# A change to a kernel

A Trainium2 kernel in raw Bass. Each change is traced through the code before it is run; then its result is given, and at the end why.

## The inputs

From the reference program:

~~~python
D_MODEL = 1024
BATCH = 1
SEQ = 256
DEPTH = 2
N_EVEN = (DEPTH + 1) // 2
N_ODD = DEPTH // 2
HEAD_DIM = 64
CONV_W = 3
A_W = D_MODEL // 2
B_W = D_MODEL - A_W
POOL_WINDOWS = (2, 4, 8, 16)
N_POOL = len(POOL_WINDOWS)
POOL_G = B_W // N_POOL
EV_IN_W = 3 * A_W + B_W
MIX_W = A_W + B_W
H_FOX = D_MODEL // (2 * HEAD_DIM)
H_MOBA = D_MODEL // (2 * HEAD_DIM)
H_ATT = H_FOX + H_MOBA
ATT_W = H_ATT * HEAD_DIM
OD_IN_W = 3 * ATT_W + H_FOX
ATTN_SCALE = HEAD_DIM ** -0.5
FOX_Q_BLOCK = 128
MOBA_BLOCK = 256
MOBA_TOPK = 3
MOBA_Q_CHUNK = 32
T5_BUCKETS = 32
T5_MAX_DIST = 128
FORGET_BIAS_INIT = 2.0
D_FF = 2816
RMS_EPS = 1e-6
DEPTH_2 = 1
N_SB_HEADS = 8
N_DIFF_HEADS = 4
N_DIFF_MAPS = 2 * N_DIFF_HEADS
SB_WIDTH = N_SB_HEADS * HEAD_DIM
DIFF_V_DIM = 2 * HEAD_DIM
DIFF_WIDTH = N_DIFF_HEADS * DIFF_V_DIM
DIFF_QK_WIDTH = N_DIFF_MAPS * HEAD_DIM
MIX_WIDTH = SB_WIDTH + DIFF_WIDTH
IN_PROJ_WIDTH = 3 * SB_WIDTH + 2 * DIFF_QK_WIDTH + DIFF_WIDTH
CONV_WIDTH = 3
PLE_DIM = 256
def setup_inputs(seed=0):
    out = dict(first_inputs(seed))
    for name, value in second_inputs(seed + 1).items():
        if name != "x":
            out[name + "_2"] = value
    return out
def setup_inputs(seed=0):
    import zlib
    import numpy as np
    out = dict(_drawn_inputs(seed))
    spreads = {}
    factors = {'ffn_conv_b': 5.917,
     'lambda_q1_2': 6.802,
     'lambda_k1_2': 5.757,
     'lambda_q2_2': 171.904,
     'g_subln_2': 2.678,
     'conv_b_2': 4.535,
     'g_ple_2': 24.791,
     'lambda_k2_2': 64.0}
    for name, (base, spread) in spreads.items():
        noise = np.random.default_rng([zlib.crc32(name.encode()), seed]).standard_normal(out[name].shape)
        drawn = base * np.exp(spread * noise) if base else spread * noise
        out[name] = jnp.asarray(drawn.astype(out[name].dtype))
    for name, factor in factors.items():
        out[name] = (out[name] * factor).astype(out[name].dtype)
    return out
~~~

## The kernel

This version passes the check below. Parts that the changes do not touch are left out, as marked.

~~~python
import math
from contextlib import ExitStack
import concourse.bass as bass
import numpy as np
from concourse import mybir
P = 128
SEQ = 256
D = 1024
DC = D // P
FF = 2816
FC = FF // P
HALF = FC // 2
HD = 64
HEADS = 8
PAIRS = 8
PLE = 256 // P
RING = 4
SLOT = HALF * P
SPAN = 3 * P
# ... lines 20 to 22 left out
BUCKETS = 32
TABLE = 512
ROWS = 2 * HEADS + 2
POOLS = 4
# ... lines 27 to 29 left out
LAMBDA_INIT = 0.8 - 0.6 * math.exp(0.0)
PHASES = [("even_in", 4, DC), ("even_out", 2, DC), ("up0", 11, DC), ("down0", 4, HALF),
          ("qkv0", 6, DC), ("out0", 2, DC), ("up1", 11, DC), ("down1", 4, HALF),
# ... lines 33 to 39 stand in the diff
           ("taps0", TAPS * FC), ("bias0", FC), ("taps1", TAPS * FC), ("bias1", FC),
           ("taps2", TAPS * 2 * FC), ("bias2", 2 * FC), ("subln", 1), ("lambdas", 4), ("gate_bias", 1), ("mid", DC)]
MID = 4
# ... lines 43 to 46 left out
def build_program(nc, streams, x_in, p_in, vectors_in, pool_in, gate_in, rel_in, onehot_in, count_in, out):
    f32, f32r = mybir.dt.float32, mybir.dt.float32r
    ALU, ACT, AX = mybir.AluOpType, mybir.ActivationFunctionType, mybir.AxisListType
# ... lines 50 to 73 left out
        return name, i + (base[name] + 1)
    EARLY_UNITS = 3
    early_units = [(base[name] + 1, s) for name in ("out0", "out1") for s in range(EARLY_UNITS)]
# ... lines 77 to 82 stand in the diff
    table_dram = nc.dram_tensor("table_dram", (ROWS, TABLE), f32, kind="Internal").ap()
    toeplitz_dram = nc.dram_tensor("toeplitz_dram", (ROWS, P, SEQ), f32, kind="Internal").ap()
    with ExitStack() as ctx:
        def sb(name, shape, dt=f32):
            return ctx.enter_context(nc.sbuf_tensor(name, shape, dt))
        def sem(name):
            return ctx.enter_context(nc.semaphore(name))
        h = sb("h", [P, DC, SEQ])
        xs = sb("xs", [P, DC, 2, SEQ], f32r)
        ys = sb("ys", [P, FC, 2, SEQ], f32r)
        ps = sb("ps", [P, PLE, 2, SEQ], f32r)
# ... lines 94 to 99 left out
        rstd = sb("rstd", [P, SEQ])
        acc = sb("acc", [P, SEQ])
# ... lines 102 to 106 left out
        ident = sb("ident", [P, P])
        ones = sb("ones", [P, P])
        neg_tri = sb("neg_tri", [P, P])
        neg_ones = sb("neg_ones", [P, P])
        ident_r = sb("ident_r", [P, P], f32r)
        not_past_r = sb("not_past_r", [P, P], f32r)
        sel = sb("sel", [P, HEADS, P], f32r)
        fcum = sb("fcum", [P, SEQ])
        neg_fcum = sb("neg_fcum", [P, 2, SEQ], f32r)
        row_max = sb("row_max", [P, 2, 4])
        row_sum = sb("row_sum", [P, 2, 4])
        row_inv = sb("row_inv", [P, 2, 4])
        row_forget = sb("row_forget", [P, 2, HEADS])
        diff = sb("diff", [P, 4, SEQ])
        lam = sb("lam", [P, 8])
        eps = sb("eps", [P, 1])
        PAD = 16
        early = qkv[:, :, :].rearrange("p c t -> p (c t)")
        counts = early[:, 0:POOLS * PAD].rearrange("p (g t) -> p g t", g=POOLS)
        pool_w = early[:, 1024:1024 + POOLS * P].rearrange("p (g d) -> p g d", g=POOLS)
        p_raw = early[:, 1536:1536 + PLE * SEQ].rearrange("p (c t) -> p c t", c=PLE)
        onehot = early[0:BUCKETS + 1, 2048:2048 + TABLE]
        rel = early[0:BUCKETS + 1, 2560:2560 + ROWS]
        table = early[0:ROWS, 3072:3072 + TABLE]
        not_past = early[:, 3584:3584 + P]
        sel_raw = early[:, 4096:4096 + HEADS * P].rearrange("p (a b) -> p a b", a=HEADS)
        def slot(n, a, b):
            return work[:, n, a:b]
        def two(n, width):
            return work[:, n, 0:2 * width].rearrange("p (c t) -> p c t", c=2)
# ... lines 137 to 139 left out
        root = slot(4, 512, 768)
        mid_sum = slot(3, 512, 768)
# ... lines 142 to 149 stand in the diff
        ple_z, ple_s, ple_t = halves(0), halves(1), halves(2)
        scores_sb = [halves(0), halves(1)]
# ... lines 152 to 156 left out
        first_squares = work[:, 0:3, :].rearrange("p a b -> p (a b)")[:, 0:DC * SEQ].rearrange("p (c t) -> p c t", c=DC)
        psum = ctx.enter_context(nc.psum_tensor("psum", [P, 8, 512], f32))
        proj, aux = psum[:, 0:RING, :], psum[:, RING:2 * RING, :]
# ... lines 160 to 164 left out
        gate_bank, forget_bank = psum[0:HEADS, 7, SEQ:2 * SEQ], psum[:, 7, SEQ:SEQ + 2 * HEADS]
        EARLY = QKV_BANKS
# ... lines 167 to 172 stand in the diff
            bank = (2 if n % 2 == 0 else RING) + parity
            return psum[:, bank:bank + 1, 0:SEQ]
        mid_square = aux[:, 0:2, 0:SEQ]
# ... lines 176 to 179 left out
        pool_landed = sem("pool_landed")
# ... lines 181 to 183 left out
        units_done = sem("units_done")
        bank_read = sem("bank_read")
# ... lines 186 to 188 left out
        square_used = sem("square_used")
        stat_ready = sem("stat_ready")
        root_ready = sem("root_ready")
        mid_mean = sem("mid_mean")
        mid_root = sem("mid_root")
        yh_ready = sem("yh_ready")
        ys_ready = sem("ys_ready")
# ... lines 196 to 200 left out
        pool_step = sem("pool_step")
        dve_step = sem("dve_step")
# ... lines 203 to 208 stand in the diff
        gated = sem("gated")
        value_ready = sem("value_ready")
        inner_ready = sem("inner_ready")
        table_sum = sem("table_sum")
        table_ready = sem("table_ready")
        table_out = sem("table_out")
        toeplitz_out = sem("toeplitz_out")
        bias_landed = sem("bias_landed")
        lam_prod = sem("lam_prod")
        lam_sum = sem("lam_sum")
        lam_exp = sem("lam_exp")
        fgate_sum = sem("fgate_sum")
        fgate_in = sem("fgate_in")
        fgate_log = sem("fgate_log")
        f_sums = sem("f_sums")
        f_turned = sem("f_turned")
# ... lines 225 to 259 left out
        def column(name, m):
            if isinstance(m, int):
                return vec[:, COLUMN[name] + m:COLUMN[name] + m + 1]
            return vec[:, ds(m + COLUMN[name], 1)]
        def each_quad(engine, first, end, body, steps=None, per_quad=0):
# ... lines 265 to 290 left out
        def _(sp):
# ... lines 292 to 304 left out
            for tile, source in ((counts, count_in), (pool_w, pool_in)):
                sp.dma_start(tile, source).then_inc(pool_landed, 16)
            for name, quads, _ in PHASES:
# ... lines 308 to 312 left out
                if name == "even_in":
                    load_quad(1)
                    for tile, source in ((p_raw, p_in), (onehot, onehot_in), (rel, rel_in), (gate_w[:, :, :], gate_in)):
                        sp.dma_start(tile, source).then_inc(consts_landed, 16)
# ... lines 317 to 327 left out
        def _(pool):
            steps = Steps(pool, pool_step)
            def split_phase(name, first, end):
                tiles = tiles_of[name]
                def split_quad(i):
                    q = i + base[name]
                    for s in pool_slots(name, q):
                        pool.wait_ge(hi_ready, q * RING + s + 1)
                        high, low = split_weights(q, s, tiles * P)
                        nc.gpsimd.tensor_tensor(low, raw[:, s, 0:tiles * P], high.bitcast(f32), ALU.subtract)\
                          .then_inc(lo_ready[s], 1)
                if name in ("out0", "out1"):
                    for i in range(first, end):
                        split_quad(i)
                else:
                    each_quad(pool, first, end, split_quad)
# ... lines 344 to 349 stand in the diff
            nc.gpsimd.memset(neg_tri[:, :], -1.0)
            nc.gpsimd.memset(ident[:, :], 0.0)
            steps(nc.gpsimd.memset(sel_raw, 0.0))
            split_phase("even_in", 1, 2)
# ... lines 354 to 363 stand in the diff
                    split_phase(name, 0, 1)
                if others:
                    split_phase(name, 1, quads)
            pool.wait_ge(gained, POOL_OUT)
            pool.wait_ge(last_scale, 1)
            for m in range(POOL_OUT):
                nc.gpsimd.tensor_tensor(h[:, m, :], h[:, m, :], rstd[:, :], ALU.mult).then_inc(pool_out_ready, 1)
        @block.scalar
        def _(act):
            steps = Steps(act, act_step)
            def round_unit(q, s, tiles):
                act.wait_ge(raw_landed[s], (q + 1) * 16)
                if not isinstance(q, int) or q >= 1 and (q, s) not in early_units:
                    act.wait_ge(units_done, q * RING + s - 3)
                nc.scalar.activation(split_weights(q, s, tiles * P)[0], raw[:, s, 0:tiles * P], ACT.Copy).then_inc(hi_ready, 1)
            def round_ahead(name, i, s):
                target, q = ahead(name, i, s)
                if target:
                    round_unit(q, s, tiles_of[target])
# ... lines 383 to 386 left out
            def wait_square(n, m):
                act.wait_ge(square_used, m + (DC * n - 1))
            def square_chunk(n, m, parity):
                nc.scalar.activation(squares(n, parity), h[:, ds(m, 1), :], ACT.Square).then_inc(square_ready, 1)
            def norm_chunk(n, m, parity):
                wait_square(n, m)
                nc.scalar.activation(xs[:, ds(m, 1), 0, :], h[:, ds(m, 1), :], ACT.Identity,
                                     scale=column(VECTORS[n][0], m)).then_inc(xh_ready, 1)
# ... lines 395 to 397 left out
            def norm_root(n):
                nc.scalar.preload_act_table(ACT.Sqrt)
                act.wait_ge(stat_ready, n + 1)
                if n == MID:
                    act.wait_ge(mid_mean, 1)
                    nc.scalar.activation(root, mid_sum, ACT.Sqrt).then_inc(root_ready, 1)
                    nc.scalar.activation(mid_rms, stat, ACT.Sqrt, bias=eps[:, :], scale=1.0 / D).then_inc(mid_root, 1)
                else:
                    nc.scalar.activation(root, stat, ACT.Sqrt, bias=eps[:, :], scale=1.0 / D).then_inc(root_ready, 1)
            nc.scalar.preload_act_table(ACT.Identity)
            act.wait_ge(vectors_landed, 16)
            for n in range(4):
# ... lines 410 to 412 left out
                for m in (2 * n, 2 * n + 1):
                    nc.scalar.activation(xs[:, m, 0, :], h[:, m, :], ACT.Identity, scale=column("mix0", m)).then_inc(xh_ready, 1)
                if n == 0:
                    round_unit(0, 0, DC)
# ... lines 417 to 422 stand in the diff
                act.wait_ge(consts_landed, 4 * 16)
                nc.scalar.activation(gate_s[:, 0, :, :], gate_w[:, :, :], ACT.Copy)
                nc.scalar.activation(ps[:, :, 0, :], p_raw, ACT.Copy).then_inc(ph_ready, 1)
                act.wait_ge(lam_sum, 1)
                nc.scalar.activation(lam[:, 2:4], aux[:, 1, 0:2], ACT.Exp).then_inc(lam_exp, 1)
# ... lines 428 to 439 stand in the diff
            act.dma_start(table_dram, table).then_inc(table_out, 16)
            def residual_out(name, n):
                def body(i):
                    for s in range(RING):
                        final = final_unit(name, i, s)
                        if not final and not is_early(name, i, s):
                            round_ahead(name, i, s)
                        act.wait_ge(bank_read, (i + base[name]) * RING + s + 1)
                        norm_chunk(n, i * RING + s, s % 2)
                        if final:
                            round_ahead(name, i, s)
                phase(name, body)
            def residual_down(name, n):
                def body(i):
                    for s in range(RING):
# ... lines 455 to 457 left out
                        if s >= 2:
                            act.wait_ge(bank_read, (i + base[name]) * RING + 2 * (s - 1))
# ... lines 460 to 463 left out
            def up(name, layer, func, chunks, both):
                taps, bias_name = f"taps{layer}", f"bias{layer}"
                def last_tap(target, padded, chunk):
                    nc.scalar.activation(target, padded[:, 2:2 + SEQ], ACT.Identity, bias=column(bias_name, chunk),
                                         scale=column(taps, chunk + 2 * chunks)).then_inc(conv_begun, 1)
                def round_product(p, c):
                    act.wait_ge(inner_ready, p + (layer * FC + 1))
                    nc.scalar.activation(ys[:, ds(p, 1), 0, :], up_a[:, c:c + 1, :], ACT.Copy).then_inc(yh_ready, 1)
                def body(i):
                    q = i + base[name]
                    begins = isinstance(i, int) and i == 0
                    for c in range(2):
# ... lines 476 to 479 left out
                        act.wait_ge(bank_read, q * RING + 2 * c + 1)
# ... lines 481 to 486 left out
                        if both:
                            act.wait_ge(bank_read, q * RING + 2 * c + 2)
# ... lines 489 to 494 left out
            def attention(layer, name, out_name):
# ... lines 496 to 513 left out
                def copy_turned(n):
# ... lines 515 to 524 left out
                    source = stick_values if order[n][0] == "stick" else turned_banks[:, :, SPAN:SPAN + P]
                    nc.scalar.activation(qkv[:, 3 * n + 2, :].rearrange("p (b d) -> p b d", b=2), source, ACT.Copy)\
                      .then_inc(turned_read, 1)
                def round_out(n):
# ... lines 529 to 533 left out
                    if n >= 2:
                        act.wait_ge(ys_ready, ys_base["att1"] + n - 1)
                    nc.scalar.activation(diff_o[n % 2], out_bank, ACT.Copy)
                    nc.scalar.activation(diff_sq, out_bank, ACT.Square).then_inc(diff_copied, 1)
                def diff_root(n):
                    act.wait_ge(diff_mean, n + 1)
                    steps(nc.scalar.activation(diff_r, diff_x, ACT.Ln))
                    nc.scalar.activation(diff_r, diff_r, ACT.Exp, scale=-0.5).then_inc(diff_guess, 1)
# ... lines 542 to 591 left out
            nc.scalar.activation(sel[:, :, :], sel_raw, ACT.Copy).then_inc(masks_rounded, 1)
# ... lines 593 to 615 left out
            for i in range(quads_of["ple"]):
                for s in range(RING):
# ... lines 618 to 626 left out
                    nc.scalar.activation(h[:, m, :], h[:, m, :], ACT.Identity, scale=column("final", m)).then_inc(gained, 1)
        @block.vector
        def _(dve):
            steps = Steps(dve, dve_step)
            def split_unit(q, s, tiles):
                dve.wait_ge(hi_ready, q * RING + s + 1)
                high, low = split_weights(q, s, tiles * P)
                nc.vector.tensor_tensor(low, raw[:, s, 0:tiles * P], high.bitcast(f32), ALU.subtract).then_inc(lo_ready[s], 1)
            def split_ahead(name, i, s):
                target, q = ahead(name, i, s)
                if target and s not in pool_slots(target, q):
                    split_unit(q, s, tiles_of[target])
# ... lines 639 to 642 left out
            def norm_low(n, m):
                dve.wait_ge(xh_ready, m + (DC * n + 1))
                nc.vector.scalar_tensor_tensor(xs[:, ds(m, 1), 1, :], h[:, ds(m, 1), :], column(VECTORS[n][0], m),
                                               xs[:, ds(m, 1), 0, :].bitcast(f32), ALU.mult, ALU.subtract).then_inc(xl_ready, 1)
            def add_square(n, m, parity):
                dve.wait_ge(square_ready, m + (DC * n + 1))
                dve.wait_ge(square_used, m + DC * n)
                if n == MID:
                    nc.vector.tensor_tensor(mid_acc[:, :], mid_acc[:, :], mid_square[:, parity, :], ALU.add)
                nc.vector.tensor_tensor(acc[:, :], acc[:, :], squares(n, parity)[:, 0, :], ALU.add).then_inc(square_used, 1)
            def norm_scale(n):
                if n == MID:
                    dve.wait_ge(stat_ready, n + 1)
                    steps(nc.vector.tensor_scalar(mid_sum, stat, EPS / D, EPS * EPS, ALU.mult, ALU.add))
                    nc.vector.scalar_tensor_tensor(mid_sum, mid_stat, 1.0 / D, mid_sum, ALU.mult, ALU.add).then_inc(mid_mean, 1)
                dve.wait_ge(root_ready, n + 1)
                steps(nc.vector.reciprocal(rstd[:, :], root))
            def scaled(out_ap, s, q):
                dve.wait_ge(units_done, q * RING + s + 1)
                return nc.vector.tensor_tensor(out_ap, proj[:, s, 0:SEQ], rstd[:, :], ALU.mult)
            def low_ys(chunk, source, name, count):
                dve.wait_ge(yh_ready, count + (ys_base[name] + 1))
                nc.vector.tensor_tensor(ys[:, chunk, 1, :], source, ys[:, chunk, 0, :].bitcast(f32), ALU.subtract)\
                  .then_inc(ys_ready, 1)
            def tap(out_ap, padded, taps, chunk, chunks, k):
                return nc.vector.scalar_tensor_tensor(out_ap, padded[:, k:k + SEQ], column(taps, chunk + k * chunks), out_ap,
                                                      ALU.mult, ALU.add)
            nc.vector.memset(ones[:, :], 1.0).then_inc(ones_ready, 1)
            nc.vector.memset(eps[:, :], EPS)
            nc.vector.memset(mid_acc[:, :], 0.0)
            steps(nc.vector.memset(lam[:, :], 0.0))
# ... lines 674 to 677 left out
            nc.vector.tensor_tensor(lam[:, 0:2], vec[:, L:L + 2], vec[:, L + 2:L + 4], ALU.mult).then_inc(lam_prod, 1)
            for m in range(DC):
                norm_low(0, m)
                if m == 1:
                    split_unit(0, 0, DC)
# ... lines 683 to 690 stand in the diff
            steps(last)
            norm_scale(0)
            def small_work():
                A, M = COLUMN["attn2"], COLUMN["mid"]
                nc.vector.tensor_tensor(vec[:, A:A + DC], vec[:, A:A + DC], vec[:, M:M + DC], ALU.mult)
                dve.wait_ge(ph_ready, 1)
                nc.vector.tensor_tensor(gate_s[:, 1, :, :], gate_w[:, :, :], gate_s[:, 0, :, :].bitcast(f32), ALU.subtract)
                nc.vector.tensor_tensor(ps[:, :, 1, :], p_raw, ps[:, :, 0, :].bitcast(f32), ALU.subtract).then_inc(ps_ready, 1)
                dve.wait_ge(table_sum, 1)
                nc.vector.tensor_copy(table, aux[0:ROWS, 2, :]).then_inc(table_ready, 1)
                dve.wait_ge(lam_exp, 1)
# ... lines 702 to 741 stand in the diff
                    small_work()
            def clear_acc():
                steps(nc.vector.memset(acc[:, :], 0.0))
            def residual_out(name, n):
                clear_acc()
                def body(i):
                    q = i + base[name]
                    for s in range(RING):
                        m = i * RING + s
                        dve.wait_ge(units_done, q * RING + s + 1)
                        nc.vector.tensor_tensor(h[:, ds(m, 1), :], h[:, ds(m, 1), :], unit_bank(name, i, s), ALU.add)\
                          .then_inc(bank_read, 1)
# ... lines 754 to 756 left out
                        dve.wait_ge(bank_read, q * RING + s + 1)
# ... lines 758 to 762 left out
            def residual_down(name, n):
                clear_acc()
                def body(i):
# ... lines 766 to 768 left out
                    for c in range(2):
                        m = i * 2 + c
                        dve.wait_ge(units_done, q * RING + 3 + c)
                        nc.vector.tensor_tensor(h[:, ds(m, 1), :], h[:, ds(m, 1), :], proj[:, c:c + 1, 0:SEQ], ALU.add)\
                          .then_inc(bank_read, 2)
# ... lines 774 to 776 left out
                        dve.wait_ge(bank_read, q * RING + 2 * c + 2)
# ... lines 778 to 782 left out
            def up(name, layer, chunks, both):
# ... lines 784 to 786 left out
                def product(p, c, value_unit):
# ... lines 788 to 790 left out
                    else:
                        dve.wait_ge(bank_read, value_unit)
                    nc.vector.tensor_tensor(up_a[:, c, :], up_s[:, c, :], up_v[:, c, :], ALU.mult).then_inc(inner_ready, 1)
                def low_product(p, c):
                    dve.wait_ge(yh_ready, p + (ys_base[name] + 1))
                    nc.vector.tensor_tensor(ys[:, ds(p, 1), 1, :], up_a[:, c:c + 1, :], ys[:, ds(p, 1), 0, :].bitcast(f32),
                                            ALU.subtract).then_inc(ys_ready, 1)
                def body(i):
                    q = i + base[name]
                    begins = isinstance(i, int) and i == 0
                    for c in range(2):
                        p = i * 2 + c
                        begun = (p + layer * FC) * (2 if both else 1) - (layer * FC if both else 0)
                        scaled(up_u[:, c, 2:2 + SEQ], 2 * c, q).then_inc(bank_read, 1)
# ... lines 805 to 811 left out
                        tap(up_a[:, c, :], up_u[:, c, :], taps, p, chunks, 0).then_inc(conv_ready, 1)
                        split_ahead(name, i, 2 * c)
                        scaled(up_g[:, c, 2:2 + SEQ] if both else up_v[:, c, :], 2 * c + 1, q).then_inc(bank_read, 1)
                        split_ahead(name, i, 2 * c + 1)
                        if both:
                            dve.wait_ge(conv_begun, begun + 2)
                            steps(tap(up_v[:, c, :], up_g[:, c, :], taps, p + FC, chunks, 1))
                            tap(up_v[:, c, :], up_g[:, c, :], taps, p + FC, chunks, 0).then_inc(value_ready, 1)
# ... lines 820 to 825 left out
            def attention(layer, name, out_name):
                order = pairs[layer]
                def read_out(u):
                    dve.wait_ge(units_done, base[name] * RING + u + 1)
                    nc.vector.tensor_tensor(qkv[:, u, :], qkv_bank(u), rstd[:, :], ALU.mult).then_inc(bank_read, 1)
                def split_next(u):
                    split_ahead(name, u // RING, u % RING)
                def logits(n):
# ... lines 834 to 846 left out
                    first = steps.mark(nc.vector.scalar_tensor_tensor(e[:, :, 0:P], S[:, :, 0:P], HD ** -0.5, b[:, :, P:SEQ],
# ... lines 848 to 1018 left out
        def _(pe):
# ... lines 1020 to 1081 left out
            def attention(layer, name, out_name, n_norm):
                order = pairs[layer]
                q0 = base[name]
                def qkv_unit(u):
                    read = q0 * RING + (0 if u == EARLY else u - QKV_BANKS + 1)
                    unit(q0 + u // RING, u % RING, qkv_bank(u), from_xs, ALL, read=read).then_inc(units_done, 1)
                def values(n, b, a, z):
                    return qkv[:, 3 * n + 2, b * P + a:b * P + z]
                def scores(n):
                    N = PAIRS * layer + n
                    kind, c = order[n]
                    pe.wait_ge(bank_read, q0 * RING + 3 * n + 2)
# ... lines 1094 to 1127 left out
                def turn(n):
                    N = PAIRS * layer + n
                    pe.wait_ge(bank_read, q0 * RING + max(3 * n + 3, EARLY + 1))
                    if n >= 1:
                        pe.wait_ge(turned_read, N)
                    for b in range(2):
                        target = stick_values[:, b, :] if order[n][0] == "stick" else turned_banks[:, b, SPAN:SPAN + P]
# ... lines 1135 to 1151 left out
                def weigh(n):
                    N = PAIRS * layer + n
                    kind = order[n][0]
                    if n == 0:
                        pe.wait_ge(root_ready, n_norm + 1)
# ... lines 1157 to 1162 left out
                    else:
                        pe.wait_ge(ys_ready, ys_base[f"att{layer}"] + n)
# ... lines 1165 to 1174 left out
                def diff_squares(n):
                    pe.wait_ge(diff_copied, n + 1)
                    nc.tensor.matmul(diff_stat, ones[:, :], diff_sq, start=True, stop=True).then_inc(diff_sum, 1)
# ... lines 1178 to 1181 left out
                if layer == 0:
                    pe.wait_ge(root_ready, n_norm + 1)
# ... lines 1184 to 1208 left out
                def out_unit(s, tiles, **flags):
                    ready = (lambda t: pe.wait_ge(ys_ready, ys_base[f"att{layer}"] + t + 1)) if s == 0 else None
# ... lines 1211 to 1234 left out
                    out_unit(3, most, stop=False)
                for s in range(RING):
                    out_unit(s, range(DC - 1, DC), start=False).then_inc(units_done, 1)
                out_rest(out_name)
            def tables():
                pe.wait_ge(consts_landed, 4 * 16)
                nc.tensor.matmul(aux[0:ROWS, 2, :], rel, onehot, start=True, stop=True).then_inc(table_sum, 1)
                pe.wait_ge(lam_prod, 1)
                nc.tensor.matmul(aux[:, 1, 0:2], ones[:, :], lam[:, 0:2], start=True, stop=True).then_inc(lam_sum, 1)
            def forget_gates():
                pe.wait_ge(ps_ready, 1)
                for t in range(DC):
                    for w, part in ((0, 0), (0, 1), (1, 0)):
                        last = nc.tensor.matmul(gate_bank, gate_s[:, w, t, :], xs[:, t, part, :],
                                                start=t == 0 and w + part == 0, stop=t == DC - 1 and w == 1)
                last.then_inc(fgate_sum, 1)
            pe.wait_ge(ones_ready, 1)
            for _ in range(WARM_UP):
                nc.tensor.matmul(aux[:, 1, 0:P], ones[:, :], ones[:, :], start=True, stop=True)
            def pool_product(j):
                pe.wait_ge(pooled_in, j + 1)
# ... lines 1256 to 1263 stand in the diff
                    if j == 0 and s < 2:
                        continue
# ... lines 1266 to 1277 stand in the diff
            out_rest("even_out")
            from_norm("up0", 1)
            down_phase("down0", "up0")
            pe.wait_ge(masks_ready, 1)
            pe.wait_ge(masks_rounded, 1)
            attention(0, "qkv0", "out0", 2)
            from_norm("up1", 3)
            down_phase("down1", "up1")
            attention(1, "qkv1", "out1", 4)
# ... lines 1287 to 1289 left out
            for i in range(quads_of["ple"]):
                q = i + base["ple"]
                for s in range(RING):
                    if i == 0 and s == 3:
                        pe.wait_ge(root_ready, 7)
                    pe.wait_ge(lo_ready[s], q + 1)
                    pe.wait_ge(bank_read, slot_read(q, s))
# ... lines 1297 to 1302 left out
                    unit(q, s, slot_bank(s), from_xs, ALL, ready=ready, read=slot_read(q, s)).then_inc(units_done, 1)
                    if i == 0 and s == 0:
                        statistics(6)
            pe.wait_ge(square_used, DC * 8 - 1)
            pe.wait_ge(bank_read, total * RING)
            nc.tensor.matmul(stat, ones[:, :], acc[:, :], start=True, stop=False)
            pe.wait_ge(square_ready, DC * 8)
            nc.tensor.matmul(stat, ones[:, :], squares(7, (DC - 1) % 2)[:, 0, :], start=False, stop=True).then_inc(stat_ready, 1)
def weight_units(w, order, split=1):
    tiles = w.reshape(-1, P, w.shape[1] // P, P).transpose(2, 1, 0, 3)[order]
    m, _, k, _ = tiles.shape
    return np.ascontiguousarray(tiles.reshape(m, P, split, k // split, P).transpose(0, 2, 1, 3, 4)).reshape(m * split, P, -1)
def channel_columns(v):
    return np.ascontiguousarray(v.reshape(-1, P).T)
def distance_bucket():
# ... lines 1318 to 1323 left out
    rows[bucket, np.arange(TABLE)] = 1.0
    rows[BUCKETS, dist < 0] = NEG
    return rows
def kernel(**inputs):
    import concourse.bacc as bacc
    from concourse.bass_utils import run_bass_kernel_spmd as run
    a = {k: np.asarray(v) for k, v in inputs.items()}
    arrays = {}
    even_order = [c + j for j in range(4) for c in (12, 4, 8, 0)]
    up_order = [c for p in range(FC) for c in (p, FC + p)]
# ... lines 1334 to 1341 stand in the diff
        arrays[f"down{layer}"] = np.ascontiguousarray(
            weight_units(w_down, natural, split=2).reshape(DC // 2, 2, 2, P, HALF * P).transpose(0, 2, 1, 3, 4)).reshape(2 * DC, P, -1)
    late_pairs = [*range(4, 8), *range(4)]
    arrays["qkv0"] = weight_units(a["od_w_in"][0][:, :3 * D], [part * DC + c for c in late_pairs for part in range(3)])
    arrays["out0"] = weight_units(a["od_w_out"][0][late_first], natural)
    arrays["qkv1"] = weight_units(a["w_in_2"][0], [kind + 4 * part + c for kind in (12, 0) for c in range(4) for part in range(3)])
    arrays["out1"] = weight_units(a["w_o_2"][0][late_first], natural)
    arrays["ple"] = np.concatenate([weight_units(a["w_ple_gate_2"][0], natural), weight_units(a["w_ple_proj_2"][0], natural)], axis=2)
    lambdas = np.zeros((P, 4), np.float32)
# ... lines 1351 to 1367 left out
    rel = np.zeros((BUCKETS + 1, ROWS), np.float32)
    rel[:BUCKETS, :HEADS], rel[:BUCKETS, HEADS:2 * HEADS] = a["rel_bias"], a["rel_bias_2"]
    rel[BUCKETS] = 1.0
    arrays["rel"] = rel
    arrays["onehot"] = distance_bucket()
    window = np.array([2 << g for g in range(POOLS)])[:, None]
# ... lines 1374 to 1384 left out
~~~

## The check

Each version is built for the chip and then run in the instruction-level simulator with its race detector on. The run must end, and the outputs must be finite and agree with the reference within bounds. A version can fail by a data race, a semaphore race, a deadlock, NaN or inf, wrong values, a read of memory that it has not written, or a refusal by the build. The simulator fills memory that was never written with NaN and refuses most reads of bytes that still belong to an earlier tile.

## Change 1, to the kernel above

~~~diff
--- before.py
+++ after.py
@@ -33,7 +33,7 @@
           ("qkv1", 6, DC), ("out1", 2, DC), ("up2", 11, DC), ("down2", 4, HALF),
           ("ple", 2, DC + PLE)]
 POOL_SLOTS = {name: ((), ()) for name, _, _ in PHASES}
-POOL_SLOTS |= {"even_in": ((2,), (0, 2)), "even_out": ((0, 2), ()), "out0": ((0, 2), ()), "out1": ((0, 2), ())}
+POOL_SLOTS |= {"even_in": ((2,), ()), "out0": ((0, 2), ()), "out1": ((0, 2), ())}
 POOL_SLOTS |= {name: ((), (0, 2)) for name in ("up0", "up1", "up2")}
 VECTORS = [("mix0", DC), ("ffn0", DC), ("mix1", DC), ("ffn1", DC), ("attn2", DC), ("ffn2", DC),
            ("ple", DC), ("final", DC), ("even_taps", TAPS * 4), ("pool_scale", POOLS),
@@ -77,6 +77,8 @@
     def is_early(name, i, s):
         return isinstance(i, int) and (base[name] + i + 1, s) in early_units
     def pool_slots(name, q):
+        if (name, q) == ("even_in", 1):
+            return (2,)
         return POOL_SLOTS[name][0 if isinstance(q, int) and q == base[name] else 1]
     def final_unit(name, i, s):
         return isinstance(i, int) and i == quads_of[name] - 1 and s == RING - 1
@@ -142,8 +144,8 @@
         mid_rms = bias[:, HEADS, :]
         pool_u, pool_a, pool_b = slot(0, 0, PAD + SEQ), slot(0, 272, 272 + PAD + SEQ), slot(1, 0, PAD + SEQ)
         even_cv = slot(1, 272, 272 + TAPS - 1 + SEQ)
-        even_c, even_a, even_b = slot(2, 0, SEQ), slot(2, 256, 512), slot(2, 512, 768)
-        even_y, even_p = slot(3, 0, SEQ), slot(3, 256, 512)
+        even_c, even_b = slot(2, 0, SEQ), slot(2, 512, 768)
+        pool_raw, rstd_squared = slot(3, 256, 512), slot(4, 0, SEQ)
         up_u, up_g = two(0, TAPS - 1 + SEQ), two(1, TAPS - 1 + SEQ)
         up_s = two(3, SEQ)
         gate_z, gate_l = work[0:HEADS, 3, 0:SEQ], work[0:HEADS, 3, 256:512]
@@ -167,6 +169,7 @@
         def qkv_bank(u):
             return turned_banks[:, 0, 0:SEQ] if u == EARLY else psum[:, u % QKV_BANKS, 0:SEQ]
         up_a, up_v = aux[:, 0:2, 0:SEQ], aux[:, 2:4, 0:SEQ]
+        even_z, even_y, pool_y = aux[:, 0, 0:SEQ], aux[:, 0, SEQ:2 * SEQ], aux[:, 1, SEQ:2 * SEQ]
         def squares(n, parity):
             if n == 7:
                 return last_square[:, parity:parity + 1, :]
@@ -203,6 +206,9 @@
         act_step = sem("act_step")
         pooled_in = sem("pooled_in")
         pooled = sem("pooled")
+        z_scaled = sem("z_scaled")
+        window_sums = sem("window_sums")
+        windowed = sem("windowed")
         even_ready = sem("even_ready")
         conv_begun = sem("conv_begun")
         conv_ready = sem("conv_ready")
@@ -344,6 +350,16 @@
             def pick(out_ap, compare, fill, at, pattern, per_row):
                 return nc.gpsimd.affine_select(out=out_ap, in_=out_ap, compare_op=compare, fill=fill, base=at, pattern=pattern,
                                                channel_multiplier=per_row)
+            def window_sum(j):
+                pool.wait_ge(z_scaled, j + 1)
+                width, source = 1, pool_u
+                for target in (pool_a, pool_b, pool_a, pool_b)[:j + 1]:
+                    steps(nc.gpsimd.tensor_tensor(target[:, PAD:PAD + SEQ], source[:, PAD:PAD + SEQ],
+                                                  source[:, PAD - width:PAD - width + SEQ], ALU.add))
+                    width, source = 2 * width, target
+                if j == 0:
+                    pool.wait_ge(pool_landed, 2 * 16)
+                nc.gpsimd.tensor_tensor(source[:, PAD:2 * PAD], source[:, PAD:2 * PAD], counts[:, j, :], ALU.mult).then_inc(window_sums, 1)
             split_phase("even_in", 0, 1)
             nc.gpsimd.memset(neg_ones[:, :], -1.0)
             nc.gpsimd.memset(not_past, 0.0)
@@ -354,10 +370,12 @@
             pick(ident[:, :], ALU.not_equal, 1.0, 0, [[-1, P]], 1)
             pick(neg_tri[:, :], ALU.is_ge, 0.0, 0, [[-1, P]], 1)
             pick(not_past, ALU.is_gt, NEG, 0, [[1, P]], -1)
-            split_phase("even_in", 2, 3)
+            window_sum(0)
             steps(pick(sel_raw, ALU.not_equal, HD ** 0.5, 0, [[-1, HEADS], [0, P]], 1))
-            split_phase("even_in", 3, 4)
+            window_sum(1)
             pick(sel_raw, ALU.not_equal, HD ** 0.5, -HD, [[-1, HEADS], [0, P]], 1).then_inc(masks_ready, 1)
+            window_sum(2)
+            window_sum(3)
             for name, quads, _ in PHASES[1:]:
                 first, others = POOL_SLOTS[name]
                 if first:
@@ -417,6 +435,10 @@
             round_unit(0, 2, DC)
             nc.scalar.activation(first_squares, h[:, :, :], ACT.Square).then_inc(square_ready, DC)
             round_unit(0, 3, DC)
+            def copy_pooled(j):
+                act.wait_ge(units_done, RING * j + 1)
+                nc.scalar.activation(pool_raw, proj[:, 0, 0:SEQ], ACT.Copy).then_inc(pooled_in, 1)
+            copy_pooled(0)
             round_ahead("even_in", 0, 0)
             norm_root(0)
             def side_input():
@@ -428,12 +450,15 @@
             def round_ys(chunk, source, scale=1.0, func=ACT.Copy):
                 nc.scalar.activation(ys[:, chunk, 0, :], source, func, scale=scale).then_inc(yh_ready, 1)
             for j in range(quads_of["even_in"]):
-                for s in range(1 if j == 0 else 0, RING):
+                if j:
+                    copy_pooled(j)
+                    round_ahead("even_in", j, 0)
+                for s in range(1, RING):
                     round_ahead("even_in", j, s)
-                act.wait_ge(pooled, j + 1)
-                round_ys(2 * j, aux[:, 0, 0:SEQ], scale=column("pool_scale", j), func=ACT.Identity)
                 act.wait_ge(even_ready, j + 1)
-                round_ys(2 * j + 1, even_y)
+                round_ys(2 * j, even_y)
+                act.wait_ge(windowed, j + 1)
+                round_ys(2 * j + 1, pool_y, scale=column("pool_scale", j), func=ACT.Identity)
                 if j == 2:
                     side_input()
             act.wait_ge(table_ready, 1)
@@ -683,8 +708,12 @@
                 if m == 5:
                     split_unit(0, 1, DC)
             dve.wait_ge(square_ready, DC)
-            nc.vector.tensor_reduce(acc[:, :], first_squares.rearrange("p c t -> p t c"), AX.X, ALU.add).then_inc(square_used, DC)
+            for half in (4, 2):
+                steps(nc.vector.tensor_tensor(first_squares[:, 0:half, :], first_squares[:, 0:half, :],
+                                              first_squares[:, half:2 * half, :], ALU.add))
+            nc.vector.tensor_tensor(acc[:, :], first_squares[:, 0, :], first_squares[:, 1, :], ALU.add).then_inc(square_used, DC)
             split_unit(0, 3, DC)
+            split_ahead("even_in", 0, 0)
             dve.wait_ge(square_used, DC)
             for padded, width in ((pool_u, PAD), (pool_a, PAD), (pool_b, PAD), (even_cv, TAPS - 1)):
                 last = nc.vector.memset(padded[:, 0:width], 0.0)
@@ -702,40 +731,37 @@
                 steps(nc.vector.tensor_tensor(lam[:, 4:5], lam[:, 3:4], lam[:, 2:3], ALU.subtract))
                 nc.vector.tensor_scalar(lam[:, 5:6], lam[:, 4:5], -LAMBDA_INIT, None, ALU.add)
                 nc.vector.tensor_scalar(lam[:, 6:7], column("subln", 0), SUBLN_KEEP, None, ALU.mult)
+            steps(nc.vector.tensor_tensor(rstd_squared, rstd[:, :], rstd[:, :], ALU.mult))
             for j in range(quads_of["even_in"]):
-                scaled(pool_u[:, PAD:PAD + SEQ], 0, j).then_inc(bank_read, 1)
-                dve.wait_ge(bank_read, RING * j + 1)
-                window, source = 1, pool_u
-                for target in (pool_a, pool_b, pool_a, pool_b)[:j + 1]:
-                    steps(nc.vector.tensor_tensor(target[:, PAD:PAD + SEQ], source[:, PAD:PAD + SEQ],
-                                                  source[:, PAD - window:PAD - window + SEQ], ALU.add))
-                    window, source = 2 * window, target
-                if j == 0:
-                    dve.wait_ge(pool_landed, 2 * 16)
-                steps(nc.vector.tensor_tensor(source[:, PAD:2 * PAD], source[:, PAD:2 * PAD], counts[:, j, :], ALU.mult))
-                if j >= 1:
-                    dve.wait_ge(pooled, j)
-                nc.vector.scalar_tensor_tensor(even_p, source[:, PAD:PAD + SEQ], 1.0 / window, pool_u[:, PAD:PAD + SEQ],
-                                               ALU.mult, ALU.subtract).then_inc(pooled_in, 1)
-                split_ahead("even_in", j, 0)
-                scaled(even_c, 1, j).then_inc(bank_read, 1)
+                dve.wait_ge(units_done, RING * j + 2)
+                dve.wait_ge(pooled_in, j + 1)
+                nc.vector.tensor_tensor(even_c, proj[:, 1, 0:SEQ], rstd_squared, ALU.mult).then_inc(bank_read, 2)
+                if j:
+                    split_ahead("even_in", j, 0)
                 split_ahead("even_in", j, 1)
-                scaled(even_a, 2, j).then_inc(bank_read, 1)
+                dve.wait_ge(pooled, j + 1)
+                nc.vector.tensor_tensor(pool_u[:, PAD:PAD + SEQ], even_z, rstd[:, :], ALU.mult).then_inc(z_scaled, 1)
+                dve.wait_ge(units_done, RING * j + 3)
+                dve.wait_ge(bank_read, RING * j + 2)
+                nc.vector.tensor_tensor(even_cv[:, 2:2 + SEQ], proj[:, 2, 0:SEQ], even_c, ALU.mult).then_inc(bank_read, 1)
+                dve.wait_ge(bank_read, RING * j + 3)
+                steps(nc.vector.tensor_scalar(even_y, even_cv[:, 2:2 + SEQ], column("even_taps", j + 2 * 4), None, ALU.mult))
+                steps(tap(even_y, even_cv, "even_taps", j, 4, 1))
+                steps(tap(even_y, even_cv, "even_taps", j, 4, 0))
                 split_ahead("even_in", j, 2)
-                dve.wait_ge(bank_read, RING * j + 3)
-                steps(nc.vector.tensor_tensor(even_cv[:, 2:2 + SEQ], even_c, even_a, ALU.mult))
-                steps(nc.vector.tensor_scalar(even_a, even_cv[:, 2:2 + SEQ], column("even_taps", j + 2 * 4), None, ALU.mult))
-                steps(tap(even_a, even_cv, "even_taps", j, 4, 1))
-                steps(tap(even_a, even_cv, "even_taps", j, 4, 0))
                 scaled(even_b, 3, j).then_inc(bank_read, 1)
                 dve.wait_ge(bank_read, RING * j + 4)
-                nc.vector.tensor_tensor(even_y, even_a, even_b, ALU.mult).then_inc(even_ready, 1)
+                nc.vector.tensor_tensor(even_y, even_y, even_b, ALU.mult).then_inc(even_ready, 1)
+                dve.wait_ge(window_sums, j + 1)
+                sums = pool_b if j % 2 else pool_a
+                nc.vector.scalar_tensor_tensor(pool_y, sums[:, PAD:PAD + SEQ], 1.0 / (2 << j), pool_u[:, PAD:PAD + SEQ],
+                                               ALU.mult, ALU.subtract).then_inc(windowed, 1)
                 if j < quads_of["even_in"] - 1:
                     split_ahead("even_in", j, 3)
-                dve.wait_ge(yh_ready, 2 * j + 1)
-                nc.vector.scalar_tensor_tensor(ys[:, 2 * j, 1, :], aux[:, 0, 0:SEQ], column("pool_scale", j),
-                                               ys[:, 2 * j, 0, :].bitcast(f32), ALU.mult, ALU.subtract).then_inc(ys_ready, 1)
-                low_ys(2 * j + 1, even_y, "even_in", 2 * j + 1)
+                low_ys(2 * j, even_y, "even_in", 2 * j)
+                dve.wait_ge(yh_ready, 2 * j + 2)
+                nc.vector.scalar_tensor_tensor(ys[:, 2 * j + 1, 1, :], pool_y, column("pool_scale", j),
+                                               ys[:, 2 * j + 1, 0, :].bitcast(f32), ALU.mult, ALU.subtract).then_inc(ys_ready, 1)
                 if j == quads_of["even_in"] - 1:
                     split_ahead("even_in", j, 3)
                 if j == 2:
@@ -1256,8 +1282,8 @@
                 if j == 0:
                     pe.wait_ge(pool_landed, 2 * 16)
                 else:
-                    pe.wait_ge(ys_ready, 2 * j - 1)
-                nc.tensor.matmul(aux[:, 0, 0:SEQ], pool_w[:, j, :], even_p, start=True, stop=True).then_inc(pooled, 1)
+                    pe.wait_ge(z_scaled, j)
+                nc.tensor.matmul(even_z, pool_w[:, j, :], pool_raw, start=True, stop=True).then_inc(pooled, 1)
             begin(0, (0, 1), slot_bank, lambda s: None, from_xs, lambda t: pe.wait_ge(xl_ready, t + 1), late=2)
             for j in range(quads_of["even_in"]):
                 for s in range(RING):
@@ -1266,12 +1292,10 @@
                     unit(j, s, slot_bank(s), from_xs, ALL, read=slot_read(j, s)).then_inc(units_done, 1)
                     if j == 0 and s == 2:
                         statistics(0)
-                    if j == 1 and s == 0:
-                        pool_product(0)
-                if j >= 1:
-                    pool_product(j)
-                if j == 1:
-                    tables()
+                    if s == (1 if j else 3):
+                        pool_product(j)
+                    if j == 2 and s == 0:
+                        tables()
             q = base["even_out"]
             begin(q, (0, 1), slot_bank, lambda s: slot_read(q, s), from_ys, lambda t: pe.wait_ge(ys_ready, t + 1), late=2)
             quad_of("even_out", from_ys)(0, (2, 3))
@@ -1334,8 +1358,8 @@
     late_first = np.r_[D // 2:D, 0:D // 2]
     natural = list(range(DC))
     arrays["even_in"] = weight_units(a["ev_w_in"][0], even_order)
-    pool_first = np.arange(D).reshape(2, D // 2 // P, P)[::-1].transpose(1, 0, 2).reshape(-1)
-    arrays["even_out"] = weight_units(a["ev_w_out"][0][pool_first], natural)
+    by_turns = np.arange(D).reshape(2, D // 2 // P, P).transpose(1, 0, 2).reshape(-1)
+    arrays["even_out"] = weight_units(a["ev_w_out"][0][by_turns], natural)
     for layer, (w_up, w_down) in enumerate(((a["ffn_w_in"][0], a["ffn_w_out"][0]), (a["ffn_w_in"][1], a["ffn_w_out"][1]),
                                             (a["w_up_2"][0], a["w_down_2"][0]))):
         arrays[f"up{layer}"] = weight_units(w_up, up_order)
~~~

### Trace

1. The diff in order.
   - `POOL_SLOTS`/`pool_slots`: Pool splits only slot 2 of `even_in` quads 0 and 1, and nothing of `even_out`.
   - Tiles: `pool_raw` at slot 3, 256:512; `rstd_squared` at slot 4, 0:256. `even_z` and `even_y` sit in aux bank 0 (psum bank 4, columns 0:256 and 256:512), `pool_y` in aux bank 1 (psum bank 5, 256:512).
   - Semaphores `z_scaled`, `window_sums`, `windowed`.
   - Pool: `window_sum(j)`.
   - ACT: `copy_pooled(j)`; conv becomes ys chunk 2j, pool 2j+1.
   - DVE: tree sum of squares, a moved split, a reordered even loop.
   - PE: `pool_product(j)` after unit (0,3) or (j,1); `tables()` after unit (2,0).
   - Host: `by_turns` row order.

2. Who splits each slot? For q=1, Pool takes 2 and DVE takes 0, 1, 3. This needs `q` to be an int in `each_quad`, whose body is left out. The passing `split_phase("even_in", 0, 1)` already relied on `isinstance(q, int)` to choose `(2,)` over `(0, 2)`, so a one-trip range evidently gives ints. For q=2, 3 and the first quad of `even_out`, DVE takes all four through `split_ahead("even_in", j, 0..3)`. The j=0, s=0 call moved ahead of the loop and is guarded by `if j:` inside. Each slot is split once.

3. Deadlock at the start? DVE's early `split_ahead("even_in", 0, 0)` waits `hi_ready` 5. ACT gives it after `copy_pooled(0)` (units_done 1) and `round_unit(1, 0)` (units_done 4+0-3 = 1). Unit 0 needs the xl chunks and `lo_ready[0]`, all issued earlier on DVE. `norm_scale(0)` needs the statistics after unit (0,2), whose low half is Pool's. No cycle.

4. Trip j=0. DVE waits units_done 2 and pooled_in 1, then bank_read = 2. It waits pooled 1; PE gives that after unit (0,3), whose low half DVE made before the loop. Then z_scaled 1, bank_read 3, 4, even_ready 1. Pool gives window_sums 1, DVE windowed 1, and ACT makes yh_ready 1 and 2. Trip j=1: `copy_pooled(1)` waits units_done 5; unit (1,0) needs bank_read 1 and `lo_ready[0]` 2, both earlier. Pool's slot 2 of quad 1 precedes `window_sum(0)`. Last trip: window_sums 4 needs z_scaled 4 only. Counts close.

5. Can bank 0 of proj be overwritten before ACT copies it? DVE adds 2 to `bank_read` only after `dve.wait_ge(pooled_in, j + 1)`, so both reads precede the release. `pool_raw` at j is rewritten after units_done 4j+1; product j-1 precedes that unit on PE, and matmuls finish in program order.

6. Window buffers. Targets end at a, b, a, b for j=0..3, matching `pool_b if j % 2 else pool_a`; widths 2, 4, 8, 16 equal `2 << j`. The largest back step is 8 against a pad of 16, zeroed by DVE before z_scaled. `pool_u` is rewritten after DVE met window_sums j, and Pool's write of `pool_a` follows z_scaled j+1, which follows DVE's read of the previous sums. RAW on `pool_u` in `pool_y` is covered through window_sums.

7. Arithmetic. `even_c` carries rstd squared, so `even_cv` equals the old product. Projecting before windowing commutes, since one acts on channels and the other on time; rstd is applied to the projection per time. `by_turns` puts conv rows first in each pair, matching the chunk swap. The tree 8→4→2→1 has `steps` between levels.

8. Operands. Every DVE instruction has at most one PSUM tensor: `tap` takes `even_cv` from SBUF and `even_y` from PSUM; `pool_y` is paired with `ys`. All PSUM writes are fp32. Pool touches SBUF only. The `rstd_squared` range is disjoint from `root` (512:768 of slot 4).

9. Bytes of `even_z`: product j waits `z_scaled` j, the increment on DVE's last read of it. `even_y` and `pool_y` are rewritten only after DVE met yh_ready 2j from the preceding trip, so ACT's reads are over.

10. Now banks, not bytes. The removed wait was `pe.wait_ge(ys_ready, 2 * j - 1)`. Does anything keep PE's write of `even_z` in bank 4 away from DVE's `low_ys(2 * j, even_y, ...)`, which reads bank 4? Take product 1. Its waits are pooled_in 2 and z_scaled 1. z_scaled 1 comes early in DVE trip 0. pooled_in 2 is ACT's, after `round_ys(1, pool_y)`, which waits windowed 1. On DVE, windowed 1 is followed by `split_ahead("even_in", 0, 3)` and only then by `low_ys(0, even_y)`. Units (1,0) and (1,1) need low halves and bank_read values from earlier in trip 0. So no printed chain puts that DVE read before PE's write; same bank and all quadrants.

11. Would it overlap in time? PE has units (1,0) and (1,1) to run after unit (0,3), so DVE often finishes first, but that is pace, not a wait. The Trainium skill's PSUM page says that a TensorE write and a VectorE access to one bank and quadrant collide even at disjoint columns, and that guarding must be by bank.

12. Second place: `tables()` after unit (2,0) writes `aux[:, 1, 0:2]`, bank 5. It waits consts_landed and lam_prod, both old. Unit (2,0) needs at most bank_read for quad 1's first bank and `lo_ready[0]` 3, both early in DVE trip 1. DVE's write of `pool_y` for j=1, ACT's `round_ys(3, pool_y)` and DVE's later read lie in bank 5, unordered with PE. The old code kept those results in SBUF slot 3 and the pooled product in bank 4.

13. Third: at j=2 ACT's Exp reads `aux[:, 1, 0:2]` while DVE may read `pool_y` in bank 5, both after yh_ready 6, with nothing between.

14. Elsewhere the kernel does order by bank: `turn` waits `max(3 * n + 3, EARLY + 1)` although the columns of its value transposes, which come first, start at 384 for that n and the early unit's end at 256.

15. Weighing. Values, counts and byte hazards close. What remains is unordered same-bank access: by PE against DVE and ACT, at product 1 first, then at `tables()`, and by ACT against DVE at the Exp of step 13. The columns are disjoint, so if the detector compares bytes only, or the measured pace separates them, the version would pass. The likelier single failure is a PSUM bank conflict.

Verdict before the run: it fails with a data race (chance of passing: 46 in 100).

### Result

The version failed with a data race.

~~~text
PsumBankConflict: PSUM bank conflict (core 0): PE WRITE(psum) and the earlier DVE READ(psum) both use PSUM bank 4, partitions 0-31, and nothing orders them: the earlier instruction is DVE instruction #40 and engine PE is only synchronized with DVE instructions through #38.
Prior Instruction I-2371 : DVE TensorTensor wait:S[yh_ready]>=1 out=[dt.float32r@ys_set+256:[[11264, 128], [1, 256]]] in=[dt.float32@psum_set+2304:[[4096, 128], [1, 256]], dt.float32@ys_set:[[11264, 128], [1, 256]]] op=AluOpType.subtract  update:S[ys_ready]++1
Current Instruction I-4595 :  PE Matmult wait:S[z_scaled]>=1 out=[dt.float32@psum_set+2048:[[4096, 128], [1, 256]]] in=[dt.float32@work_set+2560:[[3840, 128], [1, 256]], dt.float32@qkv_set+1152:[[6144, 128], [1, 128]]] start_tensor_calc=True stop_tensor_calc=True tile_size=(128, 128) tile_position=(0, 0)  update:S[pooled]++1
~~~

## Trying a fix

Step 10 found it: I-4595 is product 1 writing `even_z` after `pooled_in` 2 and `z_scaled` 1; I-2371 is `low_ys(0, even_y)` reading columns 256:512 of bank 4. Steps 12 and 13 name the same slip for `pool_y`. Both results need storage outside PSUM.

~~~diff
--- before.py
+++ after.py
@@ -145,6 +145,6 @@
         pool_u, pool_a, pool_b = slot(0, 0, PAD + SEQ), slot(0, 272, 272 + PAD + SEQ), slot(1, 0, PAD + SEQ)
         even_cv = slot(1, 272, 272 + TAPS - 1 + SEQ)
-        even_c, even_b = slot(2, 0, SEQ), slot(2, 512, 768)
-        pool_raw, rstd_squared = slot(3, 256, 512), slot(4, 0, SEQ)
+        even_c, even_y, even_b = slot(2, 0, SEQ), slot(2, 256, 512), slot(2, 512, 768)
+        pool_y, pool_raw, rstd_squared = slot(3, 0, SEQ), slot(3, 256, 512), slot(4, 0, SEQ)
         up_u, up_g = two(0, TAPS - 1 + SEQ), two(1, TAPS - 1 + SEQ)
         up_s = two(3, SEQ)
@@ -170,5 +170,5 @@
             return turned_banks[:, 0, 0:SEQ] if u == EARLY else psum[:, u % QKV_BANKS, 0:SEQ]
         up_a, up_v = aux[:, 0:2, 0:SEQ], aux[:, 2:4, 0:SEQ]
-        even_z, even_y, pool_y = aux[:, 0, 0:SEQ], aux[:, 0, SEQ:2 * SEQ], aux[:, 1, SEQ:2 * SEQ]
+        even_z = aux[:, 0, 0:SEQ]
         def squares(n, parity):
             if n == 7:
~~~

Bank 4 then holds only `even_z` in this loop, whose last DVE read is counted by `z_scaled`; bank 5 holds only the lambda sums. The ranges are those of the old `even_a` and `even_y`, and rewrites still follow `yh_ready`. `even_y` overlaps `first_squares`, already consumed by DVE. Left-out users of slots 2 and 3, and a second fault behind the first, remain the risk; the chance is good. Chance of passing: 85 in 100.

The patched version passed the check.

The run confirms that the patched layout passes; it was not run on a chip. The patch cures the fault and keeps the change's `z_scaled` wait, giving up only PSUM for `even_y` and `pool_y`. The cause's "Both results need storage outside PSUM" is too strong: a wait on `ys_ready`, as before the change, would also order product 1. `even_y` was not moved alone, with `pool_y` kept in PSUM, so steps 12 and 13 stay unproven by a run.

## Why change 1 failed

The Trainium skill's PSUM page decides it: two engines that access one bank and quadrant at the same time collide even at disjoint columns. Before the change `even_y` lay in SBUF slot 3, and `pe.wait_ge(ys_ready, 2 * j - 1)` held the product behind DVE's reads of bank 4. On a chip an actual overlap raises `PSUM_COLLISION` and can corrupt data; how often it would occur was not run.

The trace in hindsight. The verdict was right, and step 10 decided it. One detail of step 10 is loose: the low half for unit (1,0) is made by the `split_ahead` before the loop, not in trip 0, which leaves its conclusion as it is. Step 14 infers the purpose of a wait in `turn` whose surroundings are partly left out, and `slot_read`, on which steps 4, 10 and 12 lean, is also unprinted. The result settles step 15's doubt: between two engines in PSUM the detector works by bank and quadrant, not by bytes. The pairs in bank 5 of steps 12 and 13 were never reported, since the first run stopped at bank 4. The patched version has neither, because `pool_y` is in SBUF there.

To carry over. When a change moves a result into PSUM or swaps the wait of a matmul, list every engine's access to that whole bank, not only to the same columns, and find a semaphore chain that orders each two accesses by different engines to the same quadrant of it, two reads included.
